# A change to a kernel

A Trainium2 kernel in Tile. Each change is traced through the code before it is run; then its result is given, and at the end why.

## The inputs

From the reference program:

~~~python
D_MODEL = 1024
BATCH = 1
SEQ = 1024
DEPTH = 1
N_MIXERS = 2
EPS = 1e-6
N_MEM = 256
MEM_HEADS = 4
MEM_HEAD_DIM = 64
MEM_WIDTH = MEM_HEADS * MEM_HEAD_DIM
MIX_WIDTH = D_MODEL - MEM_WIDTH
ML_HEADS = 4
ML_V_DIM = MIX_WIDTH // ML_HEADS
ML_QK_DIM = ML_V_DIM // 2
ML_CONV = 4
ML_CHUNK = 128
ML_IN_WIDTH = 2 * ML_HEADS * ML_QK_DIM + 2 * MIX_WIDTH + 2 * ML_HEADS + MEM_WIDTH
MLA_HEADS = 12
MLA_NOPE = 64
MLA_ROPE = 32
MLA_V = MIX_WIDTH // MLA_HEADS
MLA_Q_RANK = 384
MLA_KV_RANK = 256
MLA_IN_WIDTH = MLA_Q_RANK + MLA_KV_RANK + MLA_ROPE + MEM_WIDTH
ROPE_THETA = 10000.0
Q_BLOCK = 128
D_FF = 4 * D_MODEL
kernel_name = 'hybrid_mlstm_mla_memory_trunk'
F32 = jnp.float32
_drawn_inputs = setup_inputs
def setup_inputs(seed: int = 0) -> dict:
    key = jax.random.key(seed)
    ks = jax.random.split(key, 32)
    def dense(k, fi, fo):
        return jax.random.normal(k, (fi, fo), F32) * (fi ** -0.5)
    def gain(k, *shape):
        return 1.0 + 0.02 * jax.random.normal(k, shape, F32)
    x = jax.random.normal(ks[0], (BATCH, SEQ, D_MODEL), F32)
    mem = jax.random.normal(ks[1], (BATCH, N_MEM, D_MODEL), F32)
    positions = (jax.random.randint(ks[2], (BATCH, 1), 0, 1024, dtype=jnp.int32)
                 + jnp.arange(SEQ, dtype=jnp.int32)[None, :])
    return {
        'x': x,
        'mem': mem,
        'positions': positions,
        'mem_norm': gain(ks[3], D_MODEL),
        'w_mem_kv': dense(ks[4], D_MODEL, 2 * MEM_WIDTH),
        'norm_mix0': gain(ks[5], D_MODEL),
        'w_in0': dense(ks[6], D_MODEL, ML_IN_WIDTH),
        'b_igate0': 0.1 * jax.random.normal(ks[7], (ML_HEADS,), F32),
        'b_fgate0': jnp.linspace(3.0, 6.0, ML_HEADS, dtype=F32) + 0.1 * jax.random.normal(ks[8], (ML_HEADS,), F32),
        'w_conv0': jax.random.normal(ks[9], (ML_CONV, 2 * ML_HEADS * ML_QK_DIM), F32) * (ML_CONV ** -0.5),
        'w_hnorm0': gain(ks[10], ML_HEADS, ML_V_DIM),
        'w_out0': dense(ks[11], D_MODEL, D_MODEL),
        'norm_ffn0': gain(ks[12], D_MODEL),
        'w_ff1_0': dense(ks[13], D_MODEL, D_FF),
        'w_ff2_0': dense(ks[14], D_FF, D_MODEL),
        'norm_mix1': gain(ks[15], D_MODEL),
        'w_in1': dense(ks[16], D_MODEL, MLA_IN_WIDTH),
        'w_qnorm1': gain(ks[17], MLA_Q_RANK),
        'w_uq1': dense(ks[18], MLA_Q_RANK, MLA_HEADS * (MLA_NOPE + MLA_ROPE)),
        'w_kvnorm1': gain(ks[19], MLA_KV_RANK),
        'w_ukv1': dense(ks[20], MLA_KV_RANK, MLA_HEADS * (MLA_NOPE + MLA_V)),
        'w_out1': dense(ks[21], D_MODEL, D_MODEL),
        'norm_ffn1': gain(ks[22], D_MODEL),
        'w_ff1_1': dense(ks[23], D_MODEL, D_FF),
        'w_ff2_1': dense(ks[24], D_FF, D_MODEL),
        'final_norm': gain(ks[25], D_MODEL),
    }
def setup_inputs(seed=0):
    import zlib
    import numpy as np
    out = dict(_drawn_inputs(seed))
    spreads = {}
    factors = {'mem_norm': 8.0,
     'norm_mix0': 3.179,
     'b_igate0': 64.0,
     'w_hnorm0': 64.284,
     'norm_ffn0': 11.645,
     'final_norm': 22.371}
    for name, (base, spread) in spreads.items():
        noise = np.random.default_rng([zlib.crc32(name.encode()), seed]).standard_normal(out[name].shape)
        drawn = base * np.exp(spread * noise) if base else spread * noise
        out[name] = __import__('jax').numpy.asarray(drawn.astype(out[name].dtype))
    for name, factor in factors.items():
        out[name] = (out[name] * factor).astype(out[name].dtype)
    return out
~~~

## The kernel

This version passes the check below. Parts that the changes do not touch are left out, as marked.

~~~python
from contextlib import ExitStack
import concourse.bass as bass
import concourse.tile as tile
from concourse import mybir
from concourse.masks import make_identity
from concourse._compat import with_exitstack
F32 = mybir.dt.float32
F32R = mybir.dt.float32r
AF = mybir.ActivationFunctionType
ALU = mybir.AluOpType
AX = mybir.AxisListType
P = 128
D = 1024
KB = D // P
S = 1024
HT = 512
TPH = HT // P
NMEM = 256
H = 4
DK = 96
DV = 192
VA = DV + 2
VCOL = 2 * DV + 4
DFF = 4096
NPAIR = DFF // (2 * P)
NCH = NPAIR // 2
EPS = 1e-6
SQK = 0.25 * DK ** -0.5
SMEM = 64 ** -0.5
@with_exitstack
def trunk_kernel(ctx, tc, a, out):
    nc = tc.nc
    V, A, G, T = nc.vector, nc.scalar, nc.gpsimd, nc.tensor
    const = ctx.enter_context(tc.tile_pool(name="const", bufs=1))
    wpool = ctx.enter_context(tc.tile_pool(name="w", bufs=1))
    qkx = ctx.enter_context(tc.tile_pool(name="qkx", bufs=2))
    cm = ctx.enter_context(tc.tile_pool(name="cm", bufs=2))
    psum = ctx.enter_context(tc.tile_pool(name="ps", bufs=8, space=bass.MemoryType.PSUM))
    dram = ctx.enter_context(tc.tile_pool(name="dr", bufs=2, space=bass.MemoryType.DRAM))
    def ps(name):
        return psum.tile([P, 512], F32, tag="ps", name=name)
    small = const.tile([P, 4 * KB + 32], F32, name="small")
    nc.scalar.dma_start(small[:, :4 * KB + 24], a["cols"])
    ones = const.tile([P, P], F32, name="ones")
    V.memset(ones, 1.0)
    spare = const.tile([P, 1], F32, name="spare")
# ... lines 47 to 50 left out
    ident = const.tile([P, P], F32, name="ident")
    make_identity(nc, ident)
    tri = const.tile([P, P], F32, name="tri")
    G.affine_select(tri, ones, pattern=[[1, P]], compare_op=ALU.is_ge, fill=0.0,
                    base=0, channel_multiplier=-1)
    last = cm.tile([P, P], F32, name="last", bufs=1)
    G.affine_select(last, ones, pattern=[[0, P]], compare_op=ALU.is_ge, fill=0.0,
                    base=-(P - 1), channel_multiplier=1)
    ones_r = cm.tile([P, P], F32R, name="ones_r", bufs=1)
    V.tensor_copy(ones_r, ones)
    mhalf = const.tile([P, 16], F32, name="mhalf")
    V.memset(mhalf, -0.5)
    g_mix, g_mem, g_ffn, g_fin = (small[:, i * KB:(i + 1) * KB] for i in range(4))
    taps = small[:, 4 * KB:4 * KB + 24].rearrange("p (b j) -> p b j", j=4)
    gbias = const.tile([P, 2 * H], F32, name="gbias")
    xa = const.tile([P, 2, KB, HT], F32R, name="xa")
    queue = []
    def first_part_of(dst, src):
        if queue:
            with tc.issue_after(queue.pop()):
                i = A.activation(dst, src, AF.Copy)
            queue.append(i.ins)
        else:
            A.activation(dst, src, AF.Copy)
    def load_w(src, n, name, pool=None, engine=G):
        raw = wpool.tile([P, 512], F32, tag="raw", name=f"r_{name}", bufs=4)
        nc.sync.dma_start(raw[:, :n], src)
        if pool:
            w = pool.tile([P, 2, 2, 512], F32R, tag="hb", name=f"w_{name}", bufs=10)
            w = w[:, :, 0]
        else:
            w = wpool.tile([P, 2, 512], F32R, tag="w", name=f"w_{name}", bufs=5)
        first_part_of(w[:, 0, :n], raw[:, :n])
        i = engine.tensor_tensor(w[:, 1, :n], raw[:, :n], w[:, 0, :n], ALU.subtract)
        if engine is V:
            tc.keep_in_program_order(i)
        return w
    def mm3(out, lh, ll, rh, rl, start, stop, goes_on=False, keep=lambda i: None):
        keep(T.matmul(out, lhsT=lh, rhs=rh, start=start, stop=False, skip_group_check=goes_on))
        keep(T.matmul(out, lhsT=lh, rhs=rl, start=False, stop=False, skip_group_check=goes_on))
        keep(T.matmul(out, lhsT=ll, rhs=rh, start=False, stop=stop, skip_group_check=goes_on))
    def split(hi, lo, src):
        A.activation(hi, src, AF.Copy)
        V.tensor_tensor(lo, src, hi, ALU.subtract)
    def split_scaled(hi, lo, src, col):
        A.activation(hi, src, AF.Copy, scale=col)
        V.scalar_tensor_tensor(lo, src, col, hi, ALU.mult, ALU.subtract)
    def add_square(acc, src, first, nm):
        n = src.shape[-1]
        if first:
            A.activation(acc[:, :n], src, AF.Square)
        else:
            sq = cm.tile([P, HT], F32, tag="tmp", name=f"sq_{nm}")
            A.activation(sq[:, :n], src, AF.Square)
            V.tensor_tensor(acc[:, :n], acc[:, :n], sq[:, :n], ALU.add)
    def rms(acc, n, nm, parts=None):
        nb = n // 32
        p = ps(f"ssq_{nm}")
        if parts:
            split(*parts, acc[:, :n])
            for i in range(2):
                T.matmul(p[:, :n], lhsT=ones_r, rhs=parts[i], start=i == 0, stop=i == 1)
        else:
            T.matmul(p[:, :n], lhsT=ones, rhs=acc[:, :n], start=True, stop=True)
        t = cm.tile([P, HT], F32, tag="tmp", name=f"rt_{nm}")
        V.transpose(t[:, :n], p[:, :n])
        c = cm.tile([P, 2, 16], F32, tag="rms_c", name=f"rc_{nm}")
        tv = t[:, :n].rearrange("p (b i) -> p b i", i=32)
        V.tensor_scalar(c[:, 0, :nb], tv[:, :, 0], 1.0 / D, EPS, ALU.mult, ALU.add)
        G.tensor_tensor(c[:, 1, :nb], c[:, 0, :nb], mhalf[:, :nb], ALU.pow)
        r = cm.tile([P, HT], F32, tag="rms_r", name=f"rr_{nm}")
        V.transpose(r[:, :n], c[:, 1, :nb].unsqueeze(2).broadcast_to([P, nb, 32]))
        return r, c[:, 1, :]
    def fast_rms(sums, n, nm):
        nb = n // 32
        p = ps(f"ssq_{nm}")
        for i, (o, s) in enumerate(sums):
            st["sum_end"] = T.matmul(p[:, :n], lhsT=o, rhs=s, start=i == 0, stop=i == len(sums) - 1).ins
        t = cm.tile([P, HT], F32, tag="tmp", name=f"rt_{nm}")
        V.transpose(t[:, :n], p[:, :n])
        c = cm.tile([P, 88], F32, tag="rms_o", name=f"rc_{nm}")[:, :48].rearrange("p (i b) -> p i b", i=3)
        z, y, u = (c[:, i, :nb] for i in range(3))
        V.tensor_scalar(z, t[:, :n].rearrange("p (b i) -> p b i", i=32)[:, :, 0], 1.0 / D, EPS, ALU.mult, ALU.add)
        A.activation(y, z, AF.Ln)
        st["exp"] = A.activation(y, y, AF.Exp, scale=-0.5).ins
# ... lines 136 to 138 left out
        r = cm.tile([P, HT], F32, tag="rms_r", name=f"rr_{nm}")
        V.transpose(r[:, :n], y.unsqueeze(2).broadcast_to([P, nb, 32]))
        return r
    def rms_cols(c, n, nm):
        nt = n // P
        r = cm.tile([P, TPH], F32, tag="rms_k", name=f"rk_{nm}")
        cv = c[:, :4 * nt].rearrange("p (t q) -> p t q", q=4)
        for q in range(4):
            V.tensor_copy(r[32 * q:32 * q + 32, :nt], cv[32 * q:32 * q + 32, :, q])
        return r
    x1d = dram.tile([2, P, KB, HT], F32, tag="x1d", name="x1d", bufs=1)
    hd = dram.tile([NPAIR, P, 7, HT], F32, tag="hd", name="hd", bufs=1)
    later = []
    def wait(n):
        for _ in range(n):
            yield
    def run(dense, side=(), every=1, finish=True):
        side = iter(side)
        for i, _ in enumerate(dense):
            if i % every == every - 1:
                next(side, None)
            if later:
                later.pop(0)()
        if finish:
            for _ in side:
                pass
    def seq(*gens):
        for g in gens:
            yield from g
    att = ExitStack()
    mem = att.enter_context(tc.tile_pool(name="mem", bufs=1))
    at = att.enter_context(tc.tile_pool(name="at", bufs=1))
    kbd = mem.tile([P, 2, 2, 2 * NMEM], F32R, name="kbd")
    vmem = mem.tile([P, 2, 2, 2, 3, 64], F32R, name="vmem")
    halo = at.tile([P, 6, 3], F32, name="halo")
    whn = at.tile([P, H * DV], F32, name="whn")
    st = {}
    def load_x(h, k):
        raw = wpool.tile([P, HT], F32, tag="xr", name=f"x{h}{k}", bufs=2)
        nc.sync.dma_start(raw, a["xT"][h, :, k])
        if h == 0 and k < 2:
            col = g_mix[:, k:k + 1]
            V.tensor_scalar(xa[:, 0, k], raw, col, None, ALU.mult)
            V.scalar_tensor_tensor(xa[:, 1, k], raw, col, xa[:, 0, k], ALU.mult, ALU.subtract)
        else:
            split_scaled(xa[:, 0, k], xa[:, 1, k], raw, g_mix[:, k:k + 1])
        return raw
    def conv(h, b, qk):
        d = b + b // 3
        raw = qk[:, d]
        acc = at.tile([P, HT], F32, tag="cacc", name=f"ca{h}{b}", bufs=2)
        A.activation(acc, raw, AF.Copy, scale=taps[:, b, 3:4])
        for j in (2, 1, 0):
            n = 3 - j
            V.scalar_tensor_tensor(acc[:, n:], raw[:, :HT - n], taps[:, b, j:j + 1], acc[:, n:], ALU.mult, ALU.add)
            if h > 0:
                V.scalar_tensor_tensor(acc[:, :n], halo[:, b, j:], taps[:, b, j:j + 1], acc[:, :n],
                                       ALU.mult, ALU.add)
        if h == 0:
            V.tensor_copy(halo[:, b], raw[:, HT - 3:])
        th = cm.tile([P, HT], F32, tag="tmp", name=f"ct{h}{b}")
        A.activation(th, acc, AF.Tanh, scale=0.5)
        V.scalar_tensor_tensor(raw, th, 1.0, acc, ALU.add, ALU.mult)
        i = b % 3
        nc.sync.dma_start(qk[32 * i:32 * i + 32, 3 + 4 * (b // 3)], qk[DK:P, d])
    def project_qk(h):
        qk = qkx.tile([P, 8, HT], F32, tag="qk", name=f"qk{h}")
        st["qk", h] = qk
        acc = cm.tile([P, HT], F32, tag="acc", name=f"acc{h}")
        for gs in ([(0, 1)] if h == 0 else [(0,), (1,)]):
            p = {b: ps(f"qk{h}{b}") for g in gs for b in range(3 * g, 3 * g + 3)}
            for k in range(KB):
                if gs[0] == 0 and k == 0:
                    nxt = load_x(h, 0)
                for g in gs:
                    w = load_w(a["w_qk"][g, k], 3 * P, f"qk{h}{g}{k}")
                    if g == 0:
                        cur = nxt
                        if k < KB - 1:
                            nxt = load_x(h, k + 1)
                        if k < KB - 1:
                            add_square(acc, cur, k == 0, f"x{h}{k}")
                        if k == KB - 2:
                            add_square(acc, nxt, False, f"x{h}{k + 1}")
                    for b in range(3):
                        c = slice(b * P, (b + 1) * P)
                        mm3(p[3 * g + b], w[:, 0, c], w[:, 1, c], xa[:, 0, k], xa[:, 1, k], k == 0, k == KB - 1)
                if gs[0] == 0 and k == KB - 2:
                    st["rbc", h], c = rms(acc, HT, f"x{h}")
                    st["rk", h] = rms_cols(c, HT, f"x{h}")
                yield
            for b in p:
                V.tensor_tensor(qk[:, b + b // 3], p[b], st["rbc", h], ALU.mult)
            later.extend([lambda b=b: conv(h, b, qk) for b in p])
    def project_v(h):
        gi = at.tile([P, H, TPH], F32, tag="gi", name=f"gi{h}")
        gf = at.tile([P, H, TPH], F32, tag="gf", name=f"gf{h}")
        vs = []
        for t in range(TPH):
            v = at.tile([P, H, VA], F32, tag="v", name=f"v{h}{t}", bufs=4)
            G.memset(v[:, :, DV:DV + 1], 1.0)
            vs.append(v)
        st["v", h], st["gi", h], st["gf", h] = vs, gi, gf
        for half in range(2):
            pv = [ps(f"v{h}{half}{t}") for t in range(TPH)]
            for k in range(KB):
                w = load_w(a["w_v"][half, k], VCOL, f"v{h}{half}{k}")
                for t in range(TPH):
                    c = slice(t * P, (t + 1) * P)
                    mm3(pv[t][:, :VCOL], xa[:, 0, k, c], xa[:, 1, k, c], w[:, 0, :VCOL], w[:, 1, :VCOL],
                        k == 0, k == KB - 1)
                if k < KB - 1:
                    yield
            for t in range(TPH):
                r = st["rk", h][:, t:t + 1]
                A.activation(vs[t][:, 2 * half:2 * half + 2, :DV],
                             pv[t][:, :2 * DV].rearrange("p (h d) -> p h d", d=DV), AF.Copy, scale=r)
                g = gf if half else gi
                V.scalar_tensor_tensor(g[:, :, t], pv[t][:, 2 * DV:VCOL], r, gbias[:, half * H:half * H + H],
                                       ALU.mult, ALU.add)
            yield
    def project_o(h, nxt=None):
        gs = [at.tile([P, H, DV], F32, tag="g", name=f"g{h}{t}", bufs=4) for t in range(TPH)]
        st["g", h] = gs
        after = []
        hr = at.tile([P, TPH], F32, tag="hr", name=f"hr{h}", bufs=2)
        V.tensor_scalar(hr, st["rk", h], 0.5, None, ALU.mult)
        for half in range(2):
            po = [ps(f"o{h}{half}{t}") for t in range(TPH)]
            for k in range(KB):
                w = load_w(a["w_o"][half, k], 2 * DV, f"o{h}{half}{k}")
                for t in range(TPH):
                    c = slice(t * P, (t + 1) * P)
                    mm3(po[t][:, :2 * DV], xa[:, 0, k, c], xa[:, 1, k, c], w[:, 0, :2 * DV], w[:, 1, :2 * DV],
                        k == 0, k == KB - 1)
                if half and nxt:
                    after.append(lambda k=k: nxt(k))
                    if k >= 3:
                        after.pop(0)()
                if k < KB - 1:
                    yield
            for t in range(TPH):
                gv = gs[t][:, 2 * half:2 * half + 2].rearrange("p h d -> p (h d)")
                A.activation(gv, po[t][:, :2 * DV], AF.Tanh, scale=hr[:, t:t + 1])
                V.scalar_tensor_tensor(gv, gv, 1.0, whn[:, 2 * half * DV:(2 * half + 2) * DV], ALU.add, ALU.mult)
            if half:
                for f in after:
                    f()
            yield
    def project_qmem(h):
        qm = mem.tile([P, 2, 2, HT], F32R, tag="qm", name=f"qm{h}")
        st["qm", h] = qm
        for b in range(2):
            p = ps(f"qm{h}{b}")
            for u in range(2):
                w = load_w(a["w_qm"][b, u], 512, f"qm{h}{b}{u}")
                for kk in range(4):
                    k = 4 * u + kk
                    c = slice(kk * P, (kk + 1) * P)
                    mm3(p, w[:, 0, c], w[:, 1, c], xa[:, 0, k], xa[:, 1, k], k == 0, k == KB - 1)
                if u == 0:
                    yield
            t = at.tile([P, HT], F32, tag="cacc", name=f"qmt{h}{b}", bufs=2)
            V.tensor_tensor(t, p, st["rbc", h], ALU.mult)
            split(qm[:, b, 0], qm[:, b, 1], t)
            yield
    def memory_load():
        xm = qkx.tile([P, KB, 2, NMEM], F32R, tag="qk", name="xm")
        acc = cm.tile([P, HT], F32, tag="acc", name="accm")
        for k in range(KB):
            raw = wpool.tile([P, HT], F32, tag="xr", name=f"xm{k}", bufs=2)
            nc.sync.dma_start(raw[:, :NMEM], a["memT"][:, k])
            split_scaled(xm[:, k, 0], xm[:, k, 1], raw[:, :NMEM], g_mem[:, k:k + 1])
            add_square(acc, raw[:, :NMEM], k == 0, f"m{k}")
            yield
        st["xm"] = xm, acc
    def memory_kv():
        xm, acc = st["xm"]
        zero = at.tile([P, HT], F32, tag="cacc", name="zero", bufs=2)
        V.memset(zero, 0.0)
        pk = []
        for b in range(2):
            p = ps(f"mk{b}")
            pk.append(p)
            for u in range(2):
                w = load_w(a["w_mk"][b, u], 512, f"mk{b}{u}")
                for kk in range(4):
                    k = 4 * u + kk
                    cc = slice(kk * P, (kk + 1) * P)
                    mm3(p[:, :NMEM], w[:, 0, cc], w[:, 1, cc], xm[:, k, 0], xm[:, k, 1], k == 0, k == KB - 1)
                if (b, u) == (1, 0):
                    rbc, c = rms(acc, NMEM, "m", [kbd[:, 1, i, :NMEM] for i in range(2)])
                    rk = rms_cols(c, NMEM, "m")
                yield
        for b, p in enumerate(pk):
            t = at.tile([P, HT], F32, tag="cacc", name=f"mkt{b}", bufs=2)
            V.tensor_tensor(t[:, :NMEM], p[:, :NMEM], rbc[:, :NMEM], ALU.mult)
            for e in range(2):
                rows = slice(64 * e, 64 * e + 64)
                own = slice(NMEM * e, NMEM * e + NMEM)
                oth = slice(NMEM * (1 - e), NMEM * (1 - e) + NMEM)
                A.activation(kbd[rows, b, :, oth], zero[rows].rearrange("p (i m) -> p i m", i=2), AF.Copy)
                A.activation(kbd[rows, b, 0, own], t[rows, :NMEM], AF.Copy)
                V.tensor_tensor(kbd[rows, b, 1, own], t[rows, :NMEM], kbd[rows, b, 0, own], ALU.subtract)
        for t in range(2):
            for j in range(2):
                A.activation(vmem[:, t, j, :, 1], zero[:, :2 * 64].rearrange("p (b d) -> p b d", b=2), AF.Copy)
        pv = [ps(f"mv{t}") for t in range(2)]
        for u in range(4):
            w = load_w(a["w_mv"][u], 512, f"mv{u}")
            for kk in range(2):
                k = 2 * u + kk
                cc = slice(kk * NMEM, (kk + 1) * NMEM)
                for t in range(2):
                    c = slice(t * P, (t + 1) * P)
                    mm3(pv[t][:, :NMEM], xm[:, k, 0, c], xm[:, k, 1, c], w[:, 0, cc], w[:, 1, cc],
                        k == 0, k == KB - 1)
            if u < 3:
                yield
        for t in range(2):
            s = at.tile([P, HT], F32, tag="cacc", name=f"mvt{t}", bufs=2)
            V.tensor_scalar(s[:, :NMEM], pv[t][:, :NMEM], rk[:, t:t + 1], None, ALU.mult)
            s = s[:, :NMEM].rearrange("p (b e d) -> p b e d", b=2, e=2)
            for b in range(2):
                split(vmem[:, t, 0, b, 0::2], vmem[:, t, 1, b, 0::2], s[:, b])
        yield
    def gates(h):
        n = H * TPH
        fl = lambda t: t.rearrange("p h c -> p (h c)")
        nt = lambda nm, bufs=1: at.tile([P, n], F32, tag=nm, name=f"{nm}{h}", bufs=bufs)
        f, ii = fl(st["gf", h]), fl(st["gi", h])
        e, u, l, a_c = nt("ge"), nt("gu"), nt("gl"), nt("ga", 2)
        bp, end = (at.tile([P, 2 * n], F32, tag=nm, name=f"{nm}{h}") for nm in ("gbp", "gend"))
        b_s, pnat, bend, pmax = bp[:, :n], bp[:, n:], end[:, :n], end[:, n:]
        V.scalar_tensor_tensor(e, f, -1.0, f, ALU.mult, ALU.max)
        A.activation(e, e, AF.Exp, scale=-1.0)
        V.tensor_scalar(u, e, 1.0, None, ALU.add)
        A.activation(l, u, AF.Ln)
        V.scalar_tensor_tensor(u, u, -1.0, e, ALU.add, ALU.subtract)
        V.tensor_tensor(l, l, u, ALU.subtract)
        V.scalar_tensor_tensor(l, f, 0.0, l, ALU.min, ALU.subtract)
        yield from wait(3)
        p = ps(f"gb{h}")
        T.matmul(p[:, 0:n], lhsT=tri, rhs=l, start=True, stop=True)
        V.tensor_copy(b_s, p[:, 0:n])
        V.tensor_tensor(a_c, ii, b_s, ALU.subtract)
        yield from wait(2)
        pt = ps(f"ga{h}")
        T.transpose(pt[:n, :P], in_=a_c, identity=ident)
        aT = cm.tile([P, HT], F32, tag="tmp", name=f"gaT{h}")[:n, :2 * P].rearrange("p (i j) -> p i j", i=2)
        V.tensor_copy(aT[:, 0], pt[:n, :P])
        V.tensor_tensor_scan(aT[:, 1], aT[:, 0], aT[:, 0], -3.0e38, ALU.max, ALU.max)
        pd = dram.tile([n, P], F32, tag="pd", name=f"pd{h}")
        nc.sync.dma_start(pd, aT[:, 1])
        yield
        pn = ps(f"gp{h}")
        T.transpose(pn[:, :n], in_=aT[:, 1], identity=ident[:n, :n])
        V.tensor_copy(pnat, pn[:, :n])
        yield
        T.matmul(pn[:, n:3 * n], lhsT=last, rhs=bp, start=True, stop=True)
        V.tensor_copy(end, pn[:, n:3 * n])
        mp = at.tile([P, H, TPH + 1], F32, tag="mprev", name=f"mp{h}", bufs=2)
        if h == 0:
            V.memset(mp[:, :, 0], 0.0)
        else:
            V.tensor_copy(mp[:, :, 0], st["mp"][:, :, TPH])
        for i in range(H):
            V.tensor_tensor_scan(mp[:, i, 1:], pmax[:, i * TPH:(i + 1) * TPH], bend[:, i * TPH:(i + 1) * TPH],
                                 mp[:, i, 0:1], ALU.max, ALU.add)
        st["mp"] = mp
        v3 = lambda t: t.rearrange("p (h c) -> p h c", c=TPH)
        m0 = mp[:, :, :TPH]
        uu, dec, emn, mend = nt("guu", 2), nt("gdec", 2), nt("gemn", 2), nt("gme")
        V.tensor_tensor(v3(mend), m0, v3(pmax), ALU.max)
        V.tensor_tensor(uu, a_c, mend, ALU.subtract)
        A.activation(uu, uu, AF.Exp)
        V.tensor_tensor(v3(dec), m0, v3(mend), ALU.subtract)
        A.activation(dec, dec, AF.Exp)
        V.tensor_tensor(v3(emn), m0, v3(pnat), ALU.max)
        V.tensor_tensor(emn, emn, b_s, ALU.add)
        A.activation(emn, emn, AF.Exp, scale=-1.0)
        st["gt", h] = dict(a=v3(a_c), mp=mp, u=v3(uu), dec=v3(dec), emn=v3(emn), pd=pd)
        yield
    def mlstm_chunk(h, t):
        c = h * TPH + t
        tok = slice(t * P, (t + 1) * P)
        nm = f"{c}"
        qk, v, gt = st["qk", h], st["v", h][t], st["gt", h]
        m = at.tile([P, H, P], F32, tag="m", name=f"m{nm}", bufs=2)
        src = gt["pd"].rearrange("(h c) j -> c h j", c=TPH)[t]
        nc.sync.dma_start(m, src.unsqueeze(0).broadcast_to([P, H, P]))
        V.tensor_tensor(m, m, gt["mp"][:, :, t].unsqueeze(2).broadcast_to([P, H, P]), ALU.max)
        w = at.tile([P, H, P], F32, tag="wt", name=f"wt{nm}", bufs=2)
# ... lines 432 to 445 left out
        if c < 2 * TPH - 1:
# ... lines 447 to 449 left out
            uk = at.tile([P, H, DK], F32, tag="uk", name=f"uk{nm}", bufs=2)
# ... lines 451 to 453 left out
        C = st.get("C")
        pn = [ps(f"n{nm}{j}") for j in range(2)]
        for i in range(H):
            o = pn[i // 2][:, (i % 2) * VA:(i % 2) * VA + DV + 1]
            T.matmul(o, lhsT=w[:, i], rhs=v[:, i, :DV + 1], start=True, stop=c == 0)
            if c > 0:
                T.matmul(o, lhsT=qa[:DK, i], rhs=C[:, i, :DV + 1], start=False, stop=True)
        if c < 2 * TPH - 1:
            pc = [ps(f"c{nm}{j}") for j in range(2)]
            C2 = at.tile([DK, H, VA], F32, tag="C", name=f"C{nm}", bufs=2)
# ... lines 464 to 473 left out
        y, g = at.tile([P, H * DV], F32, tag="y", name=f"y{nm}", bufs=4), st["g", h][t]
        st["y", h, t] = y
        sc = at.tile([P, 5, H], F32, tag="sc", name=f"sc{nm}", bufs=2)
# ... lines 477 to 493 left out
    def scores(h, t):
        c, tok, qm = h * TPH + t, slice(t * P, (t + 1) * P), st["qm", h]
        cst = at.tile([P, 3, H], F32, tag="cst", name=f"cst{c}", bufs=2)
        nmax, sm, rs = (cst[:, i] for i in range(3))
        prs = []
        for b in range(2):
            own = slice(2 * b, 2 * b + 2)
            p = ps(f"cs{c}{b}")
            mm3(p, qm[:, b, 0, tok], qm[:, b, 1, tok], kbd[:, b, 0], kbd[:, b, 1], True, True)
            pv = p.rearrange("p (e m) -> p e m", e=2)
            V.tensor_reduce(nmax[:, own], pv, AX.X, ALU.max)
            V.tensor_scalar(nmax[:, own], nmax[:, own], -SMEM, None, ALU.mult)
            pr = at.tile([P, 2, NMEM], F32, tag="pr", name=f"pr{c}{b}", bufs=2)
            for e in range(2):
                i = 2 * b + e
                A.activation(pr[:, e], pv[:, e], AF.Exp, bias=nmax[:, i:i + 1], scale=SMEM,
                             accum_out=sm[:, i:i + 1])
            V.reciprocal(rs[:, own], sm[:, own])
            for e in range(2):
                V.tensor_scalar(pr[:, e], pr[:, e], rs[:, 2 * b + e:2 * b + e + 1], None, ALU.mult)
            prs.append(pr)
        return prs
    def transposes(h, t, prs, pT):
        for b in range(2):
            pt = ps(f"ct{h * TPH + t}{b}")
            for e in range(2):
                for mb in range(2):
                    j = 2 * e + mb
                    T.transpose(pt[:, j * P:(j + 1) * P], in_=prs[b][:, e, mb * P:(mb + 1) * P], identity=ident)
            tok = slice(t % 2 * P, t % 2 * P + P)
            split(pT[:, 4 * b:4 * b + 4, 0, tok], pT[:, 4 * b:4 * b + 4, 1, tok],
                  pt.rearrange("p (j t) -> p j t", t=P))
    def values(h, t, pT):
        po = ps(f"co{h * TPH + t}")
        for b in range(2):
            o = po[:, b * 2 * P:(b + 1) * 2 * P]
            for e in range(2):
                for mb in range(2):
                    v = [vmem[:, mb, i, b].rearrange("p a d -> p (a d)")[:, 64 * e:64 * e + P] for i in range(2)]
                    j = 4 * b + 2 * e + mb
                    mm3(o, v[0], v[1], pT[:, j, 0], pT[:, j, 1], j % 4 == 0, j % 4 == 3)
        tok = slice((t - 1) * P, (t + 1) * P)
        V.tensor_copy(st["ym", h][:, :, tok], po.rearrange("p (b t) -> p b t", b=2))
    def tiles(h):
        st["ym", h] = at.tile([P, 2, HT], F32, tag="ym", name=f"ym{h}", bufs=2)
        pT = qkx.tile([P, 2 * H, 2, 2 * P], F32R, tag="qk", name=f"pT{h}")
        prs = scores(h, 0)
        yield from wait(3 - h)
        for t in range(TPH):
            transposes(h, t, prs, pT)
            if t < TPH - 1:
                prs = scores(h, t + 1)
            yield from wait(2)
            if t % 2:
                yield from wait(1)
                values(h, t, pT)
    def transpose_y(h, k):
        if k < 6:
            p = ps(f"yt{h}{k}")
            for t in range(TPH):
                T.transpose(p[:, t * P:(t + 1) * P], in_=st["y", h, t][:, k * P:(k + 1) * P], identity=ident)
        else:
            p = st["ym", h][:, k - 6]
        split(xa[:, 0, k], xa[:, 1, k], p)
    def project_out(h, nxt=None):
        acc = cm.tile([P, HT], F32, tag="acc", name=f"facc{h}")
        st["facc", h] = acc
        for b in range(KB):
            res = wpool.tile([P, HT], F32, tag="xr", name=f"res{h}{b}", bufs=2)
            nc.sync.dma_start(res, a["xT"][h, :, b])
            p = ps(f"wo{h}{b}")
            for u in range(2):
                w = load_w(a["w_out"][b, u], 512, f"wo{h}{b}{u}")
                for kk in range(4):
                    k = 4 * u + kk
                    c = slice(kk * P, (kk + 1) * P)
                    mm3(p, w[:, 0, c], w[:, 1, c], xa[:, 0, k], xa[:, 1, k], k == 0, k == KB - 1)
                if b == KB - 1 and nxt:
                    for k in range(4 * u, 4 * u + 4):
                        nxt(k)
                if u == 0:
                    yield
            if b == 0:
                x1 = st["x1", h] = qkx.tile([P, KB, HT], F32, tag="qk", name=f"x1{h}")
            V.tensor_tensor(x1[:, b], p, res, ALU.add)
            if h and b == KB - 1:
                sq = st["last_sq"] = cm.tile([P, HT], F32, tag="tmp", name="sq_last")
                st["squared"] = A.activation(sq, x1[:, b], AF.Square).ins
            else:
                add_square(acc, x1[:, b], b == 0, f"f{h}{b}")
            if b % 2:
                nc.sync.dma_start(x1d[h, :, b - 1:b + 1], x1[:, b - 1:b + 1])
            yield
    chunks = lambda h: seq(*(mlstm_chunk(h, t) for t in range(TPH)))
    run(project_qk(0))
    nc.sync.dma_start(gbias, a["gbias"].partition_broadcast(P))
    nc.sync.dma_start(whn, a["whn"].partition_broadcast(P))
    run(project_v(0), memory_load())
    run(seq(memory_kv(), project_qmem(0)), seq(wait(4), gates(0)))
    run(project_o(0), tiles(0))
    run(seq(project_qk(1), project_v(1)), chunks(0), every=2)
    rest = seq(gates(1), tiles(1), chunks(1))
    run(seq(project_qmem(1), project_o(1, lambda k: transpose_y(0, k))), rest, finish=False)
    run(project_out(0, lambda k: transpose_y(1, k)), rest)
    att.close()
    fp = ctx.enter_context(tc.tile_pool(name="ff", bufs=1))
    def right_tile(nm):
        return fp.tile([P, 2, 2, HT], F32R, tag="hb", name=nm, bufs=10)
    B11, B21, B22, T1, T2 = ([right_tile(f"{nm}_{k}") for k in range(2)] for nm in ("B11", "B21", "B22", "T1", "T2"))
    T3, T4 = ([xa[:, :, k:k + 2] for k in (b, b + 2)] for b in (0, 4))
    gain = lambda b: g_ffn[:, b:b + 1]
    ORDER = ("1", "2", "6", "5", "7", "4", "3")
    BEGUN = 6
    def w_parts(pool, srcs, nm, homes=None, on=None, both=None, on_v="36"):
        raw = {}
        def load(key):
            tag, bufs = ("xr", 2) if key == "22" else ("raw", 4)
            r = wpool.tile([P, 512], F32, tag=tag, name=f"r_{nm}{key}", bufs=bufs)
            nc.sync.dma_start(r, srcs[key])
            raw[key] = r
        if both is not None:
            r = pool.tile([P, 2, 512], F32, tag="hraw", name=f"r_{nm}", bufs=2)
            nc.sync.dma_start(r, both.rearrange("i p c -> p i c"))
            raw["11"], raw["21"] = r[:, 0], r[:, 1]
        for key in srcs:
# ... lines 619 to 622 left out
            elif key in homes:
                raw[key] = homes[key]
                nc.sync.dma_start(raw[key], srcs[key])
        sums, made = {}, {}
        def comb(key, x, y, op):
            t = pool.tile([P, 512], F32, tag="sum", name=f"{key}_{nm}", bufs=3)
            i = (on or G).tensor_tensor(t, x, y, op)
            if on:
                tc.keep_in_program_order(i)
            sums[key] = t
            return t
        def add_up():
            comb("S1", raw["21"], raw["22"], ALU.add)
            comb("S2", sums["S1"], raw["11"], ALU.subtract)
# ... lines 637 to 639 left out
        def get(i):
            if i not in made:
                made[i] = make(i, on or lows)
            return made[i]
        lows = None
        def again(*keys):
            nonlocal lows
            lows = V
            for key in keys:
                load(key)
        get.again = again
        def make(i, lows):
# ... lines 652 to 667 left out
            w = wpool.tile([P, 2, 512], F32R, tag="w", name=f"w{i}_{nm}", bufs=5)
# ... lines 669 to 675 left out
    def pair_parts(p, homes=None, on=None):
        return w_parts(fp, {f"{i + 1}{j + 1}": a["w_ff1"][2 * p + i, j] for i in range(2) for j in range(2)},
                       f"a{p}", homes, on, a["w_ff1"][2 * p:2 * p + 2, 0] if p > 1 else None,
                       "3645" if p < BEGUN else "36")
    x0, dense = st["x1", 0], project_out(1)
    hraw = [fp.tile([P, 2, HT], F32, tag="hraw", name=f"hs_{i}", bufs=2) for i in range(2)]
    for i, _ in enumerate(dense):
        if i == 4:
            r = rms(st["facc", 0], HT, "f0", [T2[0][:, i, 0] for i in range(2)])[0]
            tc.keep_in_program_order(A.preload_act_table_set("natural_log_exp_and_others"))
        if i >= 6 and i < 14:
            b = i - 6
            V.scalar_tensor_tensor(x0[:, b], x0[:, b], gain(b), r, ALU.mult, ALU.mult)
            t = (B11 if b < 4 else B21)[b % 4 // 2][:, :, b % 2]
            split(t[:, 0], t[:, 1], x0[:, b])
        if i == 8:
            a0 = pair_parts(0, {"21": hraw[1][:, 0], "22": hraw[1][:, 1], "11": hraw[0][:, 1]})
            a0.again()
    x1_ = st["x1", 1]
    def other_half():
        r = fast_rms([(ones, st["facc", 1]), (ones, st["last_sq"])], HT, "f1")
        keep = tc.keep_in_program_order
        def high(dst, b, src):
            A.activation(dst[b // 2][:, 0, b % 2], src, AF.Copy)
        def low(dst, b, src):
            keep(V.tensor_tensor(dst[b // 2][:, 1, b % 2], src, dst[b // 2][:, 0, b % 2], ALU.subtract))
        def norm(k):
            keep(V.scalar_tensor_tensor(x1_[:, k], x1_[:, k], gain(k), r, ALU.mult, ALU.mult))
        def t1(b):
            keep(V.tensor_tensor(x0[:, b], x1_[:, b], x0[:, b], ALU.subtract))
            high(T1, b, x0[:, b])
# ... lines 707 to 751 left out
    SLOT = {i: n for n, i in enumerate(ORDER)}
    def product1(bank, w, i, start):
        r = right[i]
        for k in range(4):
            c = slice(k * P, (k + 1) * P)
            mm3(bank, w[:, 0, c], w[:, 1, c], r[k // 2][:, 0, k % 2], r[k // 2][:, 1, k % 2],
                start and k == 0, k == 3, not start, tc.keep_in_program_order)
    def relu_square(dst, src):
        A.activation(dst, src, AF.Relu)
        A.activation(dst, dst, AF.Square)
    class Pair:
        pass
    def early():
        pairs = [Pair() for _ in range(BEGUN)]
        units, steps = {}, None
        def unit(u):
            if u < 2 * BEGUN:
                units[u] = load_w(a["w_ff1"][u // 2 * 2, u % 2], 512, f"e{u}", engine=G if u < 5 else V)
            elif u - 2 * BEGUN < 3:
                a0("657"[u - 2 * BEGUN])
        def sum_up(o):
            tc.keep_in_program_order(V.tensor_tensor(o.s0, o.s0, o.Y, ALU.add))
# ... lines 774 to 778 left out
        for j in range(2 * BEGUN):
            o = pairs[j // 2]
            if j % 2 == 0:
                o.p, o.X = j // 2, ps(f"fX{j // 2}")
                product1(o.X, units.pop(j), "1", True)
                if o.p:
                    tag = ("acc", "acc", "tmp", "tmp", "rms_r")[o.p - 1]
                    o.s0 = cm.tile([P, HT], F32, tag=tag, name=f"hs{o.p}")
                else:
                    o.s0 = hraw[0][:, 0]
                A.activation(o.s0, o.X, AF.Copy)
            else:
                o.Y = ps(f"fY{o.p}")
                if j == 1:
                    steps = other_half()
                    next(steps)
                    with tc.issue_after(st["sum_end"]):
                        product1(o.Y, units.pop(j), "2", True)
# ... lines 797 to 805 left out
            if j >= 2:
                for _ in range(n):
                    next(steps, None)
        return pairs, steps, sum_up
    def first_part(p):
# ... lines 811 to 815 left out
        if p > 1:
            o.h = qkx.tile([P, 7, HT], F32, tag="qk", name=f"hq{p}")
            o.s = [o.h[:, SLOT[i]] for i in "173"]
        elif p:
            o.s = [None, hraw[1][:, 1], cm.tile([P, HT], F32, tag="rms_r", name="hs_1")]
# ... lines 821 to 824 left out
        else:
            A.activation(o.s[0], o.X, AF.Copy)
        return o
    def second_part(o):
        if o.p not in begun:
            o.Y = ps(f"fY{o.p}")
            product1(o.Y, o.w("2"), "2", True)
            V.tensor_tensor(o.s[0], o.s[0], o.Y, ALU.add)
            relu_square(o.s[0], o.s[0])
    def third_part(o):
        product1(o.X, o.w("6"), "6", False)
        A.activation(o.s[1], o.X, AF.Copy)
    def product5(o):
        o.Z = ps(f"fZ{o.p}")
        product1(o.Z, o.w("5"), "5", True)
    def product7(o):
        product1(o.X, o.w("7"), "7", False)
        A.activation(o.s[2], o.X, AF.Copy)
    def sixth_part(o):
        if o.p < 2:
            o.h = qkx.tile([P, 7, HT], F32, tag="qk", name=f"hq{o.p}")
        else:
            product7(o)
        h22 = o.h[:, SLOT["3"]]
        V.tensor_tensor(h22, o.s[2], o.Z, ALU.add)
        if o.p in begun:
            relu_square(o.h[:, SLOT["1"]], o.s[0])
        relu_square(h22, h22)
    def fourth_part(o):
        product1(o.X, o.w("4"), "4", False)
        h21 = o.h[:, SLOT["2"]]
        relu_square(h21, o.X)
    def fifth_part(o):
        product1(o.Z, o.w("3"), "3", False)
        h12 = o.h[:, SLOT["7"]]
        V.tensor_tensor(h12, o.s[1], o.Z, ALU.add)
        relu_square(h12, h12)
        if o.p < NPAIR - 2:
# ... lines 863 to 866 left out
            V.tensor_tensor(t4, h21, t2, ALU.subtract)
            nc.sync.dma_start(hd[o.p], o.h)
        else:
            for n in (0, 1, 4, 6):
                nc.sync.dma_start(hd[o.p, :, n], o.h[:, n])
    begun, steps, sum_up = early()
    begun, old = {o.p: o for o in begun}, None
    def go_on(n):
        for _ in range(n):
            next(steps, None)
    for p in range(NPAIR):
        cur = first_part(p)
# ... lines 879 to 913 left out
    def load_x1(h):
        x1.append(qkx.tile([P, KB, HT], F32, tag="qk", name=f"xo{h}"))
        for b in range(0, KB, 4):
            nc.sync.dma_start(x1[h][:, b:b + 2], x1d[h, :, b:b + 2])
        for b in range(2, KB, 4):
            nc.sync.dma_start(x1[h][:, b:b + 2], x1d[h, :, b:b + 2])
    def right_parts(c, n):
        raw = fp.tile([P, 2, HT], F32, tag="hraw", name=f"hr{c}{n}", bufs=2)
        nc.sync.dma_start(raw, hd[2 * c:2 * c + 2, :, n].rearrange("q p t -> p q t"))
        t = right_tile(f"hb{c}{n}")
        split(t[:, 0], t[:, 1], raw)
        return t
    def product2(banks, w, r, start):
        for e in range(2):
            for k in range(2):
                c = slice((2 * e + k) * P, (2 * e + k + 1) * P)
                mm3(banks[e], w[:, 0, c], w[:, 1, c], r[:, 0, k], r[:, 1, k], start and k == 0, k == 1, not start)
    def add_out(i, h, o, banks):
        for e in range(2):
            x = x1[h][:, 4 * i + o.ob + e]
            V.tensor_tensor(x, x, banks[e], ALU.add)
    def two(nm, o):
        return [ps(f"{nm}{o.c}{o.ob}{e}") for e in range(2)]
    def quarter_first(c, q, rights):
        o = Pair()
        o.c, o.ob, o.r = c, 2 * q, rights
        o.w = w_parts(fp, {f"{i + 1}{j + 1}": a["w_ff2"][c, q, i, j] for i in range(2) for j in range(2)}, f"b{c}{q}")
        o.X = two("gX", o)
        if "1" not in rights:
            rights["1"] = right_parts(c, SLOT["1"])
        product2(o.X, o.w("1"), rights["1"], True)
        add_out(0, 0, o, o.X)
        return o
    def step(o, i):
# ... lines 948 to 953 left out
        elif i == "6":
            product2(o.X, o.w(i), o.r[i], False)
            add_out(0, 1, o, o.X)
        elif i == "5":
# ... lines 958 to 960 left out
        elif i == "7":
            product2(o.X, o.w(i), o.r[i], False)
            add_out(1, 1, o, o.X)
        elif i == "4":
            product2(o.X, o.w(i), o.r[i], False)
            add_out(1, 0, o, o.X)
        else:
            product2(o.Z, o.w(i), o.r[i], False)
            add_out(0, 1, o, o.Z)
    last_pair, old = old, None
# ... lines 971 to 993 left out
    def last_chunk():
# ... lines 995 to 997 left out
        ws, waiting, outs, late = {}, None, [], []
        for h, t0, n in ((0, 0, HT), (1, 0, HT // 2), (1, HT // 2, HT // 2)):
            tok = slice(t0, t0 + n)
            acc = cm.tile([P, HT], F32, tag="acc", name=f"oacc{h}{t0}")
            for b in range(KB):
# ... lines 1003 to 1008 left out
                for j in range(2):
                    w = ws[b - e, j]
                    for k in range(2):
                        cc = slice((2 * e + k) * P, (2 * e + k + 1) * P)
                        mm3(p[:, :n], w[:, 0, cc], w[:, 1, cc], hs[j, h][:, 0, k, tok], hs[j, h][:, 1, k, tok],
                            j == 0 and k == 0, j == 1 and k == 1)
                x = x1[h][:, b, tok]
                V.tensor_tensor(x, x, p[:, :n], ALU.add)
                if b < KB - 2 or t0 == 0:
                    add_square(acc, x, b == 0, f"o{h}{t0}{b}")
                else:
                    sq = fp.tile([P, HT], F32, tag="sum", name=f"sq_o{h}{t0}{b}", bufs=3)
                    A.activation(sq[:, :n], x, AF.Square)
                    late.append(sq)
                if waiting and b == 3:
                    outs.append(finish(*waiting))
            while outs:
                outs.pop()()
            if not late:
                late = fp.tile([P, 2, 2, HT], F32R, tag="hb", name=f"sum_o{h}{t0}", bufs=10)[:, 0]
                split(late[:, 0, :n], late[:, 1, :n], acc[:, :n])
                late = [(ones_r, late[:, i, :n]) for i in range(2)]
            else:
                late = [(ones, s[:, :n]) for s in [acc, *late]]
            waiting, late = (h, t0, n, late), []
        finish(*waiting)()
    def finish(h, t0, n, sums):
        tok = slice(t0, t0 + n)
        r = fast_rms(sums, n, f"o{h}{t0}")
        on_pool = {(0, 0): range(KB), (1, 0): (0, 1, 3, 4, 5, 7), (1, HT // 2): (3, 7)}[h, t0]
        def write():
            for b in range(KB):
                o = x1[h][:, b, tok]
                A.activation(o, o, AF.Copy, scale=g_fin[:, b:b + 1])
                (G if b in on_pool else V).tensor_tensor(o, o, r[:, :n], ALU.mult)
                if b % 2:
                    nc.sync.dma_start(out[h, :, b - 1:b + 1, tok], x1[h][:, b - 1:b + 1, tok])
        return write
    last_chunk()
def _lay_out(i):
    import numpy as np
    c = np.ascontiguousarray
    def halves(xT, n):
        return c(xT.reshape(KB, P, -1, n).transpose(2, 1, 0, 3))
    def blocks(w):
        n = w.shape[1] // P
        return c(w.reshape(2, 4, P, n, P).transpose(3, 0, 2, 1, 4).reshape(n, 2, P, 512))
    def cols(v):
        return v.reshape(KB, P).T
# ... lines 1058 to 1060 left out
    for s in range(2):
        for b in range(3):
            base = s * H * DK
            order += list(range(base + b * DK, base + (b + 1) * DK))
            order += list(range(base + 3 * DK + 32 * b, base + 3 * DK + 32 * b + 32))
    o0 = qk_w + H * DV
    g0 = o0 + H * DV
# ... lines 1068 to 1070 left out
    conv = i["w_conv0"][:, order].reshape(4, 6, P).transpose(2, 1, 0).reshape(P, 24)
    wmv = i["w_mem_kv"][:, NMEM:]
    return {
        "xT": halves(i["x"][0].T, HT),
        "memT": c(i["mem"][0].T.reshape(KB, P, NMEM).transpose(1, 0, 2)),
        "cols": c(np.concatenate([cols(i["norm_mix0"]), cols(i["mem_norm"]), cols(i["norm_ffn0"]),
                                  cols(i["final_norm"]), conv], axis=1)),
# ... lines 1078 to 1082 left out
        "w_qm": blocks(wqm),
        "w_mk": blocks(i["w_mem_kv"][:, :NMEM]),
        "w_mv": c(wmv.reshape(4, 2, P, NMEM).transpose(0, 2, 1, 3).reshape(4, P, 512)),
        "w_out": blocks(i["w_out0"]),
        "w_ff1": blocks(i["w_ff1_0"]),
# ... lines 1088 to 1090 left out
def kernel(**inputs):
    import numpy as np
    import concourse.bacc as bacc
    from concourse.bass_utils import run_bass_kernel_spmd
    need = ["x", "mem", "mem_norm", "w_mem_kv", "norm_mix0", "w_in0", "b_igate0", "b_fgate0", "w_conv0",
            "w_hnorm0", "w_out0", "norm_ffn0", "w_ff1_0", "w_ff2_0", "final_norm"]
    arrays = _lay_out({k: np.asarray(inputs[k]) for k in need})
    nc = bacc.Bacc("TRN2", target_bir_lowering=False, num_devices=1)
    aps = {k: nc.dram_tensor(k, v.shape, mybir.dt.from_np(v.dtype), kind="ExternalInput").ap()
           for k, v in arrays.items()}
    out = nc.dram_tensor("out", (2, P, KB, HT), F32, kind="ExternalOutput").ap()
# ... lines 1102 to 1107 left out
~~~

## The check

Each version is built for the chip and then run in the instruction-level simulator with its race detector on. The run must end, and the outputs must be finite and agree with the reference within bounds. A version can fail by a data race, a semaphore race, a deadlock, NaN or inf, wrong values, a read of memory that it has not written, or a refusal by the build. The simulator fills memory that was never written with NaN and refuses most reads of bytes that still belong to an earlier tile. Tile gives a tile its slot at its first write; tiles of one tag take their slots in the order in which the code first writes them, while other ready work may be reordered; a deadlock over slots is found when the kernel is built.

## Change 1, to the kernel above

~~~diff
--- before.py
+++ after.py
@@ -107,9 +107,10 @@
         nb = n // 32
         p = ps(f"ssq_{nm}")
         if parts:
-            split(*parts, acc[:, :n])
-            for i in range(2):
-                T.matmul(p[:, :n], lhsT=ones_r, rhs=parts[i], start=i == 0, stop=i == 1)
+            split(*parts, acc)
+            terms = [x[:, c:c + n] for x in parts for c in range(0, HT, n)]
+            for i, x in enumerate(terms):
+                T.matmul(p[:, :n], lhsT=ones_r, rhs=x, start=i == 0, stop=i == len(terms) - 1)
         else:
             T.matmul(p[:, :n], lhsT=ones, rhs=acc[:, :n], start=True, stop=True)
         t = cm.tile([P, HT], F32, tag="tmp", name=f"rt_{nm}")
@@ -165,6 +166,16 @@
     def seq(*gens):
         for g in gens:
             yield from g
+    def turns(*gens):
+        gens = [iter(g) for g in gens]
+        while gens:
+            for g in list(gens):
+                try:
+                    next(g)
+                except StopIteration:
+                    gens.remove(g)
+                else:
+                    yield
     att = ExitStack()
     mem = att.enter_context(tc.tile_pool(name="mem", bufs=1))
     at = att.enter_context(tc.tile_pool(name="at", bufs=1))
@@ -302,20 +313,32 @@
             V.tensor_tensor(t, p, st["rbc", h], ALU.mult)
             split(qm[:, b, 0], qm[:, b, 1], t)
             yield
+    def memory_zeros():
+        zero = at.tile([P, HT], F32, tag="cacc", name="zero", bufs=2)
+        V.memset(zero, 0.0)
+        for b in range(2):
+            for e in range(2):
+                rows = slice(64 * e, 64 * e + 64)
+                oth = slice(NMEM * (1 - e), NMEM * (1 - e) + NMEM)
+                A.activation(kbd[rows, b, :, oth], zero[rows].rearrange("p (i m) -> p i m", i=2), AF.Copy)
+        for t in range(2):
+            for j in range(2):
+                A.activation(vmem[:, t, j, :, 1], zero[:, :2 * 64].rearrange("p (b d) -> p b d", b=2), AF.Copy)
     def memory_load():
         xm = qkx.tile([P, KB, 2, NMEM], F32R, tag="qk", name="xm")
         acc = cm.tile([P, HT], F32, tag="acc", name="accm")
-        for k in range(KB):
+        for k in range(0, KB, 2):
             raw = wpool.tile([P, HT], F32, tag="xr", name=f"xm{k}", bufs=2)
-            nc.sync.dma_start(raw[:, :NMEM], a["memT"][:, k])
-            split_scaled(xm[:, k, 0], xm[:, k, 1], raw[:, :NMEM], g_mem[:, k:k + 1])
-            add_square(acc, raw[:, :NMEM], k == 0, f"m{k}")
+            nc.sync.dma_start(raw.rearrange("p (k m) -> p k m", m=NMEM), a["memT"][:, k:k + 2])
+            for i in range(2):
+                split_scaled(xm[:, k + i, 0], xm[:, k + i, 1], raw[:, i * NMEM:(i + 1) * NMEM],
+                             g_mem[:, k + i:k + i + 1])
+            yield
+            add_square(acc, raw, k == 0, f"m{k}")
             yield
         st["xm"] = xm, acc
     def memory_kv():
         xm, acc = st["xm"]
-        zero = at.tile([P, HT], F32, tag="cacc", name="zero", bufs=2)
-        V.memset(zero, 0.0)
         pk = []
         for b in range(2):
             p = ps(f"mk{b}")
@@ -327,7 +350,8 @@
                     cc = slice(kk * P, (kk + 1) * P)
                     mm3(p[:, :NMEM], w[:, 0, cc], w[:, 1, cc], xm[:, k, 0], xm[:, k, 1], k == 0, k == KB - 1)
                 if (b, u) == (1, 0):
-                    rbc, c = rms(acc, NMEM, "m", [kbd[:, 1, i, :NMEM] for i in range(2)])
+                    qm = mem.tile([P, 2, 2, HT], F32R, tag="qm", name="qm_m")
+                    rbc, c = rms(acc, NMEM, "m", [qm[:, 0, i] for i in range(2)])
                     rk = rms_cols(c, NMEM, "m")
                 yield
         for b, p in enumerate(pk):
@@ -336,13 +360,8 @@
             for e in range(2):
                 rows = slice(64 * e, 64 * e + 64)
                 own = slice(NMEM * e, NMEM * e + NMEM)
-                oth = slice(NMEM * (1 - e), NMEM * (1 - e) + NMEM)
-                A.activation(kbd[rows, b, :, oth], zero[rows].rearrange("p (i m) -> p i m", i=2), AF.Copy)
                 A.activation(kbd[rows, b, 0, own], t[rows, :NMEM], AF.Copy)
                 V.tensor_tensor(kbd[rows, b, 1, own], t[rows, :NMEM], kbd[rows, b, 0, own], ALU.subtract)
-        for t in range(2):
-            for j in range(2):
-                A.activation(vmem[:, t, j, :, 1], zero[:, :2 * 64].rearrange("p (b d) -> p b d", b=2), AF.Copy)
         pv = [ps(f"mv{t}") for t in range(2)]
         for u in range(4):
             w = load_w(a["w_mv"][u], 512, f"mv{u}")
@@ -543,7 +562,7 @@
             transposes(h, t, prs, pT)
             if t < TPH - 1:
                 prs = scores(h, t + 1)
-            yield from wait(2)
+            yield from wait(3 - h)
             if t % 2:
                 yield from wait(1)
                 values(h, t, pT)
@@ -585,13 +604,14 @@
                 nc.sync.dma_start(x1d[h, :, b - 1:b + 1], x1[:, b - 1:b + 1])
             yield
     chunks = lambda h: seq(*(mlstm_chunk(h, t) for t in range(TPH)))
+    memory_zeros()
     run(project_qk(0))
     nc.sync.dma_start(gbias, a["gbias"].partition_broadcast(P))
     nc.sync.dma_start(whn, a["whn"].partition_broadcast(P))
     run(project_v(0), memory_load())
-    run(seq(memory_kv(), project_qmem(0)), seq(wait(4), gates(0)))
-    run(project_o(0), tiles(0))
-    run(seq(project_qk(1), project_v(1)), chunks(0), every=2)
+    rest = seq(wait(1), gates(0), wait(4), tiles(0), chunks(0))
+    run(seq(project_qmem(0), turns(memory_kv(), project_o(0))), rest, finish=False)
+    run(seq(project_qk(1), project_v(1)), rest, every=2)
     rest = seq(gates(1), tiles(1), chunks(1))
     run(seq(project_qmem(1), project_o(1, lambda k: transpose_y(0, k))), rest, finish=False)
     run(project_out(0, lambda k: transpose_y(1, k)), rest)
~~~

### Trace

1. The diff, hunk by hunk.
 - `rms`: the `parts` branch splits all of `acc` and sums `terms` into bank `p`.
 - `turns`: a new round-robin generator.
 - `memory_zeros`: `zero` (pool `at`, tag `cacc`) is copied to the off-diagonal blocks of `kbd` and to `vmem[..., 1]`.
 - `memory_load`: two k blocks per `xr` tile, and `acc` becomes 512 wide.
 - `memory_kv`: the zeros leave it, and the scratch for `rms` moves from `kbd` to a new tile `qm_m` (pool `mem`, tag `qm`).
 - `tiles`: `wait(2)` becomes `wait(3 - h)`.
 - Driver: `project_qmem(0)` comes first, then `turns(memory_kv(), project_o(0))`. The side generator `rest` holds gates, tiles and chunks and is shared by two `run` calls.

2. `rms` terms. For the memory call n=256, so `range(0, HT, n)` gives c=0 and 256, and two parts give four terms. The first has start at i=0, the last has stop at i=3, and all go to `p[:, :256]`. Does the sum cover every k? `add_square(acc, raw, ...)` puts even k in columns 0..255 and odd k in 256..511, and the four matmuls add both halves of the high and low parts. The sum is complete. For the other printed caller ("f0") n=HT gives one c per part, two terms, as before. The parts are `qm[:, 0, i]`, [128, 512] F32R, the shape of `acc`. The shapes agree.

3. `memory_load`. At k=0 the DMA fills `raw` as [128, 2, 256] from `a["memT"][:, 0:2]`; `_lay_out` makes `memT` [P, KB, NMEM]. For i=0,1 the splits write `xm[:, 0]` and `xm[:, 1]` with gain columns 0 and 1. A middle trip, k=4, writes `xm[:, 4]` and `xm[:, 5]`; the last, k=6, writes 6 and 7. Each trip yields twice, so there are eight yields as before. `acc` is 512 wide from its first write at k=0, so `split(*parts, acc)` reads only written bytes.

4. `memory_zeros`. Does anything overwrite the zeros before `scores` reads them? The old scratch `kbd[:, 1, i, :NMEM]` would have, but that argument is now `qm[:, 0, i]`. The later writers of `kbd` touch only `own`: for e=0 columns 0..255 of rows 0..63, for e=1 columns 256..511 of rows 64..127. The zeros cover `oth`, the complement. In `vmem` the later split uses `0::2`, planes 0 and 2, and the zeros are plane 1. Both closed. Partition starts are 0 and 64, and each activation has its operands in SBUF.

5. Emission order of the new driver. `project_qmem(0)` has two blocks with two yields each, so dense steps 1 to 4. Then `turns` alternates: step 5 is memory_kv (0,0), 6 `project_o`, 7 memory_kv (0,1), 8 `project_o`, 9 memory_kv (1,0) with the `rms` call, 10 `project_o`, 11 (1,1), 12 `project_o`, 13 the `kbd` own writes and the first `w_mv` unit.
 The side: `wait(1)` takes advance 1; `gates(0)` yields 3+2+1+1+1 = 8 times, advances 2 to 9; `wait(4)` takes 10 to 13; advance 14 reaches `scores(0, 0)`. That comes after dense step 14, so the `kbd` own blocks (step 13) are traced before their first read. The data order of `kbd` is right.

6. Tag `qm`. The pool is `mem = att.enter_context(tc.tile_pool(name="mem", bufs=1))`, and neither `qm{h}` nor `qm_m` passes `bufs`. The tag has one slot. Who takes it, in order? `split(qm[:, b, 0], qm[:, b, 1], t)` in `project_qmem(0)` with b=0 is the first write of `qm0`, at dense step 2. `qm_m` is first written in `split(*parts, acc)` at step 9. So `qm0` holds the slot and `qm_m` needs its release.

7. When can `qm0` be released? A release depends on all accessors of the tile. They include `mm3(p, qm[:, b, 0, tok], qm[:, b, 1, tok], kbd[:, b, 0], kbd[:, b, 1], True, True)` in `scores(0, t)` for t=0..3, where `qm = st["qm", h]`. Does `memory_kv` rebind `st["qm", 0]`? No, its `qm` is a local name, so `scores` still reads `qm0`. All those reads are traced at advance 14 or later, after step 9.

8. Do those reads need anything that comes after `qm_m`? They read `kbd[:, b, 0]` and `kbd[:, b, 1]` over all rows, own blocks included. The own blocks come from `t`, written by `V.tensor_tensor(t[:, :NMEM], p[:, :NMEM], rbc[:, :NMEM], ALU.mult)`. `rbc` comes from `rms`, whose matmuls read `rhs=x`, slices of `qm_m`. The circle is:
 - `qm_m` first write waits for the release of `qm0`;
 - that waits for `scores(0, ·)`;
 - `scores` waits for the `kbd` own blocks;
 - they wait for `rbc`, the sum matmuls and the write of `qm_m`.
 Reordering of other ready work cannot break it, because every link is a data dependency or the one slot. In the earlier driver `memory_kv()` preceded `project_qmem(0)`, in which order `qm_m` would have been free before `qm0`; the new driver swaps the two. The circle stands on every schedule.

9. Remaining places. PSUM has eight slots: at step 9 `pk` holds two, `po` four, `ssq_m` one, and `gates` at most one, eight in all, each with a reader not waiting on a further slot. `wait(3 - h)` is 3 for h=0 and 2 for h=1, pacing only. `iter(side)` of a generator returns it, so `rest` continues in the second `run`. Tag `xr` keeps two slots with the same tile size. Part of `mlstm_chunk` is left out; its slots cannot remove the circle. No space is added, since `qm_m` shares an existing slot of its own shape.

10. Weighing. The wider sum, the paired load and the early zeros close. One fault remains, certain on every schedule: the single `qm` slot, taken by `qm0` and wanted by `qm_m` before `qm0` can be read. A deadlock over slots is found when the kernel is built, before any value is computed, so the expected result is a deadlock reported at build.

Verdict before the run: it deadlocks (chance of passing: 3 in 100).

### Result

The version deadlocked.

~~~text
DeadlockException: Deadlock detected!
Tile v10_2175 (needed by I-2176, InstMemset from kernel.py::250) is waiting for a slot of tag 'v' of pool 'at' (bufs=4); all of that tag's slots are held by v00_434, v01_436, v02_438, v03_440.
Tile x12_1663 (needed by I-1664, InstDMACopy from kernel.py::189) is waiting for a slot of tag 'xr' of pool 'w' (bufs=2); all of that tag's slots are held by x10_1635, x11_1644.
Tile qm_m_1037 (needed by I-1039, InstActivation from kernel.py::93) is waiting for a slot of tag 'qm' of pool 'mem' (bufs=1); all of that tag's slots are held by qm0_834.
Tile m3_2253 (needed by I-2254, InstDMACopy from kernel.py::448) is waiting for a slot of tag 'm' of pool 'at' (bufs=2); all of that tag's slots are held by m1_1946, m2_2094.
Tile wt2_2097 (needed by I-2098, InstActivation from kernel.py::452) is waiting for a slot of tag 'wt' of pool 'at' (bufs=2); all of that tag's slots are held by wt0_1792, wt1_1949.
Tile w_o011_1426 (needed by I-1427, InstActivation from kernel.py::74) is waiting for a slot of tag 'w' of pool 'w' (bufs=5); all of that tag's slots are held by w_mv0_1144, w_mv1_1205, w_mv2_1239, w_mv3_1312, w_o010_1409.
Tile r_o015_1557 (needed by I-1558, InstDMACopy from kernel.py::77) is waiting for a slot of tag 'raw' of pool 'w' (bufs=4); all of that tag's slots are held by r_o011_1424, r_o012_1441, r_o013_1458, r_o014_1540.
If the tiles on a line above must be live at the same time, raise bufs= for their tag or give some of them another tag.
  line 1122, in kernel: with tile.TileContext(nc, schedule_with_timeline_sim=True) as tc:
~~~

## Trying a fix

Steps 6 to 8 found this: `qm_m_1037` needs the one slot of tag 'qm' in pool 'mem', held by `qm0_834`, whose readers need `rbc`. The scratch needs a slot whose holders never wait on it; tag `w` has five, already [P, 2, 512] F32R.

~~~diff
--- before.py
+++ after.py
@@ -351,6 +351,6 @@
                     mm3(p[:, :NMEM], w[:, 0, cc], w[:, 1, cc], xm[:, k, 0], xm[:, k, 1], k == 0, k == KB - 1)
                 if (b, u) == (1, 0):
-                    qm = mem.tile([P, 2, 2, HT], F32R, tag="qm", name="qm_m")
-                    rbc, c = rms(acc, NMEM, "m", [qm[:, 0, i] for i in range(2)])
+                    parts = wpool.tile([P, 2, HT], F32R, tag="w", name="sum_m", bufs=5)
+                    rbc, c = rms(acc, NMEM, "m", [parts[:, i] for i in range(2)])
                     rk = rms_cols(c, NMEM, "m")
                 yield
~~~

The earlier `w` tiles are released by matmuls traced before the scratch, and the four sum matmuls release the scratch, so the circle is gone. No space is added. The risk is a second circle hidden by the first: PSUM reaches eight live tiles near `scores`, and chunks now start later beside `project_v(1)`, whose `v` tiles wait for them. The left-out part of `mlstm_chunk` likely leaves room. Chance of passing: 84 in 100.

The patched version passed the check.

The run confirms that the circle is gone and that no second one lay behind it; the patched version was not run on a chip. The patch cures the fault and alters only where the scratch of `rms` lies; the rest of the change stays. It gives up one of the five `w` slots while the sums are formed, so one fewer weight tile can be held ahead. The forecast's room in `mlstm_chunk` was a guess at left-out lines. No hunk was tested alone.

## Why change 1 failed

The rule comes from the code and the message: two tiles of a one-slot tag cannot be used when any use of the one written first depends on a result computed through the second. Before the change the scratch for `rms` lay in `kbd`, so it needed no slot of its own, and `memory_kv()` ran before `project_qmem(0)`, so the own blocks of `kbd` waited for no reader of `qm0`.

On a chip. The build stops while the instructions are being ordered, so no program exists and nothing reaches a chip.

The trace in hindsight. The verdict was right, and by the real cause. Steps 6 to 8 decided it, and their order of dense steps 2 and 9 and advance 14 (1 + 8 + 4 + 1) holds when recounted.

Step 9 says of the eight banks "each with a reader not waiting on a further slot". In the failing version `mk0` and `mk1` are read by the multiply with `rbc`, and `ssq_m` is filled from `qm_m`, so all three wait on the `qm` slot, as step 8 shows. The count of eight (2 + 4 + 1 + 1) holds.

The patched version passed with the new `rms` terms, paired loads, early zeros and new driver order together.

To carry over. When a tile is added to a one-slot tag, or the order in which the tag's tiles are first written changes, find which tile is written first and whether any of its uses depends on a result computed through a tile written later.
